# A change to a kernel

A Trainium2 kernel in Tile for eight cores. Each change is traced through the code before it is run; then its result is given, and at the end why.

## The inputs

From the reference program:

~~~python
D_MODEL = 1024
BATCH = 1
SEQ = 512
DEPTH = 1
HEAD_DIM = 64
POOL_WINDOWS = (2, 4, 8, 16)
POOL_WIDTH = D_MODEL // 4
POOL_GROUP = POOL_WIDTH // len(POOL_WINDOWS)
RWKV_WIDTH = 3 * D_MODEL // 8
RWKV_HEADS = RWKV_WIDTH // HEAD_DIM
DECAY_LORA = 64
ICLR_LORA = 64
GATE_LORA = 128
VRES_LORA = 32
RWKV_GN_EPS = 64e-5
RWKV_COLS = 3 * RWKV_WIDTH + DECAY_LORA + ICLR_LORA + GATE_LORA
MLSTM_WIDTH = D_MODEL - POOL_WIDTH - RWKV_WIDTH
MLSTM_HEADS = MLSTM_WIDTH // HEAD_DIM
MLSTM_CONV = 4
MLSTM_CHUNK = 64
MLSTM_COLS = 4 * MLSTM_WIDTH + 2 * MLSTM_HEADS
D_MIX = POOL_WIDTH + RWKV_WIDTH + MLSTM_WIDTH
D_IN = POOL_WIDTH + RWKV_COLS + MLSTM_COLS
N_EXPERTS = 32
TOP_K = 4
D_FF = D_MODEL
SWIGLU_LIMIT = 7.0
SWIGLU_ALPHA = 1.702
MOE_BLOCK = 256
LN_EPS = 1e-5
DEEPNORM_ALPHA = (2 * DEPTH) ** 0.25
DEEPNORM_BETA = (8 * DEPTH) ** -0.25
kernel_name = 'hybrid_pool_rwkv7_mlstm_moe_deepnorm'
F32 = jnp.float32
~~~

The reference program's inputs, by name, type and shape, before any split over the cores:

~~~text
x: bfloat16 [1, 512, 1024]
w_in: bfloat16 [1, 1024, 3212]
pool_w: bfloat16 [1, 4, 64, 64]
pool_scale: bfloat16 [1, 256]
rwkv_mu: bfloat16 [1, 1408]
rwkv_w0: bfloat16 [1, 384]
rwkv_w2: bfloat16 [1, 64, 384]
rwkv_a0: bfloat16 [1, 384]
rwkv_a2: bfloat16 [1, 64, 384]
rwkv_g2: bfloat16 [1, 128, 384]
rwkv_kk_scale: bfloat16 [1, 384]
rwkv_ka: bfloat16 [1, 384]
rwkv_rk: bfloat16 [1, 6, 64]
rwkv_lnx_g: bfloat16 [1, 384]
rwkv_lnx_b: bfloat16 [1, 384]
rwkv_v0: bfloat16 [0, 384]
rwkv_v1: bfloat16 [0, 1024, 32]
rwkv_v2: bfloat16 [0, 32, 384]
mlstm_conv_w: bfloat16 [1, 4, 768]
mlstm_conv_b: bfloat16 [1, 768]
mlstm_b_i: bfloat16 [1, 6]
mlstm_b_f: bfloat16 [1, 6]
mlstm_norm_g: bfloat16 [1, 384]
w_out: bfloat16 [1, 1024, 1024]
ln1_g: bfloat16 [1, 1024]
ln1_b: bfloat16 [1, 1024]
router_w: bfloat16 [1, 1024, 32]
router_b: bfloat16 [1, 32]
w_gate_up: bfloat16 [1, 32, 1024, 2048]
b_gate_up: bfloat16 [1, 32, 2048]
w_down: bfloat16 [1, 32, 1024, 1024]
b_down: bfloat16 [1, 32, 1024]
ln2_g: bfloat16 [1, 1024]
ln2_b: bfloat16 [1, 1024]
~~~

## The kernel

This version passes the check below. Parts that the changes do not touch are left out, as marked.

~~~python
import ml_dtypes
import numpy as np
import concourse.bass as bass
import concourse.tile as tile
from concourse import mybir
A = mybir.AluOpType
AF = mybir.ActivationFunctionType
F32 = mybir.dt.float32
BF = mybir.dt.bfloat16
ALPHA = 2.0 ** 0.25
CAP = 128
GROUPS = [list(range(8))]
def input_shard_spec():
    ax = ("core_a", "core_b", "hbm")
    return {
        "w_gate_up": (None, ax, None, None),
        "w_down": (None, ax, None, None),
        "b_gate_up": (None, ax, None),
    }
def _consts():
    p = np.arange(128)
    q, r = p // 64, p % 64
# ... lines 23 to 34 left out
    cols["iota"] = np.tile(np.arange(CAP)[None, :], (128, 1))
    cols["caus"] = le
    cols["rst"] = np.tile((np.arange(256) % 64 != 0)[None, :], (128, 1))
# ... lines 38 to 43 left out
    def pack(d, dt):
        off, o = {}, 0
        for k, v in d.items():
            off[k] = (o, v.shape[1])
            o += v.shape[1]
        return off, np.concatenate([np.asarray(v, np.float32) for v in d.values()], 1).astype(dt)
# ... lines 50 to 59 left out
def kernel(tc, ins, outs, dbg=None):
    nc = tc.nc
    mm = nc.tensor.matmul
    act = nc.scalar.activation
    dve, pool_e, sc = nc.vector, nc.gpsimd, nc.scalar
# ... lines 65 to 69 left out
    rc_d = nc.inline_tensor(rc, name="c_rc")
    def dump(name, ap):
        if dbg is not None and dbg.get("name") == name:
            nc.gpsimd.dma_start(out=dbg["out"](ap), in_=ap)
    ctxs = []
    def openp(name, space="sb", bufs=1, **kw):
        g = (tc.sbuf_pool if space == "sb" else tc.psum_pool)(name=name, bufs=bufs, **kw)
        ctxs.append(g)
        return g, g.__enter__()
# ... lines 79 to 82 left out
    def ps(name, dt=F32):
        return psp.tile([128, 512 if dt == F32 else 1024], dt, name=name, tag="ps")
    def bcast(ap, shape):
        return ap.to_broadcast(shape)
    cb = per.tile([128, ba.shape[1]], BF, name="cb")
    cf = per.tile([128, fa.shape[1]], F32, name="cf")
    def C(k):
        o, n = bo[k]
        return cb[:, o:o + n]
    def CF(k):
        o, n = fo[k]
        return cf[:, o:o + n]
    yall = per.tile([128, 8, 64], BF, name="yall")
    allh = per.tile([128, 4, 2, 512], BF, name="allh")
    gm = per.tile([128, 4, 4], F32, name="gm")
    hf = per.tile([128, 512], F32, name="hf")
    hb = per.tile([128, 512], BF, name="hb")
    lnp = per.tile([128, 4, 512], BF, name="lnp")
    rb = per.tile([128, 32], BF, name="rb")
    bgu_r = per.tile([64, 128], BF, name="bgu_r")
    bgu = per.tile([128, 64], F32, name="bgu")
    bgu1 = per.tile([128, 64], F32, name="bgu1")
    bdn = per.tile([32, 1024], BF, name="bdn")
    gT = per.tile([32, 64], BF, name="gT")
    prjA = wp.tile([128, 8192], BF, name="wgu", tag="wgu", bufs=6)
    prjB = wp.tile([128, 8192], BF, name="wgu", tag="wgu", bufs=6)
# ... lines 109 to 113 left out
    wo = wp.tile([128, 8, 1024], BF, name="wdn", tag="wdn", bufs=1)
    mixg, mx = openp("mix")
    tpg, tp = openp("tmp", bufs=2)
    pw = mx.tile([64, 138], BF, name="pw")
    cw = mx.tile([128, 5], BF, name="cw")
    mugd = mx.tile([128, 1], BF, name="mugd")
    bif = mx.tile([128, 2], BF, name="bif")
    rows = mx.tile([128, 3, 64], BF, name="rows")
    w2bd = mx.tile([128, 2, 128], BF, name="w2bd")
    g2 = mx.tile([128, 64], BF, name="g2")
    pwt = mx.tile([128, 2, 64], BF, name="pwt")
    psc = mx.tile([128, 2], BF, name="psc")
    rct = mx.tile([128, 2, 64], F32, name="rct")
    xr = mx.tile([128, 512], BF, name="xr")
    rwb = mx.tile([128, 8, 32], BF, name="rwb")
    lnr = mx.tile([16, 128], BF, name="lnr")
    w_in = ins["w_in"]
    ld = nc.sync.dma_start
    la = nc.scalar.dma_start
    lg_ = nc.gpsimd.dma_start
# ... lines 134 to 140 left out
    def wsl(o, n, dyn):
        src = w_in[0, :, bass.ds(h * dyn + o, n)] if dyn else w_in[0, :, o:o + n]
        return src.rearrange("(k p) n -> p k n", p=128)
    ld(out=Wh[:, :, 192:448], in_=wsl(R0 + 1152, 256, 0))
    for c0, o in ((64, R0 + 384), (0, R0), (128, R0 + 768)):
        ld(out=Wh[:, :, c0:c0 + 64], in_=wsl(o, 64, 64))
    with nc.allow_non_contiguous_dma(reason="gate columns"):
        ld(out=Wg, in_=wsl(Q0 + 1536, 12, 0))
    for i in (2, 3, 0, 1):
        ld(out=Wh[:, :, 448 + 64 * i:512 + 64 * i], in_=wsl(Q0 + 384 * i, 64, 64))
    ld(out=Wp[:], in_=wsl(0, 256, 0))
    def hsl(name):
        return ins[name][0, bass.ds(h * 64, 64)].unsqueeze(1)
    with nc.allow_non_contiguous_dma(reason="small params"):
        la(out=pw[:, 3:5], in_=ins["rwkv_mu"][0, 1152:1280].rearrange("(g c) -> c g", g=2))
        la(out=pw[:, 10:74], in_=ins["rwkv_w2"][0, :, bass.ds(h * 64, 64)])
        la(out=pw[:, 74:138], in_=ins["rwkv_a2"][0, :, bass.ds(h * 64, 64)])
        la(out=cb[:, 128:], in_=cb_d[:, 128:])
        mu3 = ins["rwkv_mu"][0, 0:1152].rearrange("(g c) -> g c", g=3)[:, bass.ds(h * 64, 64)]
        lg_(out=pw[:, 0:3], in_=mu3.rearrange("g c -> c g"))
        lg_(out=pw[:, 5:6], in_=hsl("rwkv_w0"))
        lg_(out=pw[:, 6:7], in_=hsl("rwkv_a0"))
        lg_(out=pw[:, 7:8], in_=hsl("rwkv_kk_scale"))
        lg_(out=pw[:, 8:9], in_=hsl("rwkv_ka"))
        lg_(out=pw[:, 9:10], in_=ins["rwkv_rk"][0, bass.ds(h, 1), :].rearrange("a c -> c a"))
        lg_(out=mugd[:], in_=ins["rwkv_mu"][0, 1280:1408].unsqueeze(1))
        for j, n in enumerate(("mlstm_b_i", "mlstm_b_f")):
            lg_(out=bif[:, j:j + 1], in_=ins[n][0, bass.ds(h, 1)].partition_broadcast(128))
        for j in range(2):
            lg_(out=cw[64 * j:64 * j + 64, 0:4], in_=ins["mlstm_conv_w"][0, :, bass.ds(h * 64 + 384 * j, 64)].rearrange("t c -> c t"))
            lg_(out=cw[64 * j:64 * j + 64, 4:5], in_=ins["mlstm_conv_b"][0, bass.ds(h * 64 + 384 * j, 64)].unsqueeze(1))
    def late_loads():
        ld(out=cf[:], in_=cf_d[:, :])
        for g in range(2):
            ld(out=pwt[64 * g:64 * g + 64, :, :], in_=ins["pool_w"][0, g:4:2, :, :].rearrange("j c d -> c j d"))
        ld(out=rct[:], in_=rc_d[bass.ds(pid, 1), :, :].rearrange("a p (j t) -> p (a j) t", j=2))
        with nc.allow_non_contiguous_dma(reason="small params"):
            ld(out=psc[:], in_=ins["pool_scale"][0, :].rearrange("(j c) -> c j", j=2))
        ld(out=g2[:], in_=ins["rwkv_g2"][0, :, bass.ds(h * 64, 64)])
        for j, n in enumerate(("rwkv_lnx_g", "rwkv_lnx_b", "mlstm_norm_g")):
            ld(out=rows[:, j, :], in_=ins[n][0, bass.ds(h * 64, 64)].partition_broadcast(128))
    smalls = []
    def later_loads():
        def ld(**kw):
            smalls.append(kw)
        ld(out=rwb[:], in_=ins["router_w"][0, :, :].rearrange("(k p) e -> p k e", p=128))
        for j, n in enumerate(("ln1_g", "ln1_b")):
            ld(out=lnr[8 * j:8 * j + 8, :], in_=ins[n][0, :].rearrange("(k p) -> k p", p=128))
        ld(out=rb[:], in_=ins["router_b"][0, :].partition_broadcast(128))
        for dh in range(2):
            ld(out=xr[64 * dh:64 * dh + 64, :], in_=ins["x"][0, bass.ds(pid * 64, 64), 512 * dh:512 * dh + 512])
        for j, n in enumerate(("ln1_g", "ln1_b", "ln2_g", "ln2_b")):
            for dh in range(2):
                ld(out=lnp[64 * dh:64 * dh + 64, j, :], in_=ins[n][0, 512 * dh:512 * dh + 512].partition_broadcast(64))
        ld(out=bgu_r[:], in_=ins["b_gate_up"][0, :, :].rearrange("e (b f) -> (e b) f", f=128))
        ld(out=bdn[:], in_=ins["b_down"][0, :, :])
    wgu, wdn, wld = [None] * 4, [None] * 4, []
    depth = [6]
    def wdma(out, in_):
        i = nc.sync.dma_start(out=out, in_=in_)
        if len(wld) >= 6:
            tc.add_manual_dep(i.ins, wld[-depth[0]].ins.name, mybir.DependencyInfo(mybir.DependencyClass.Sync, mybir.DependencyReason.DATA), reason="throttle")
        wld.append(i)
        if smalls:
            nc.sync.dma_start(**smalls.pop(0))
    def load_gu(e):
        wgu[e] = []
        src = ins["w_gate_up"][0, e, :, :].rearrange("(k p) (t q n) -> p k t q n", p=128, t=2, q=2)
        for q in range(2):
            t = wp.tile([128, 8192], BF, name="wgu", tag="wgu", bufs=6)
            w = t[:].rearrange("p (k t n) -> p k t n", k=8, t=2)
            wgu[e].append(w)
            for k in range(0, 8, 2):
                for t_ in range(2):
                    wdma(w[:, k:k + 2, t_, :], src[:, k:k + 2, t_, q, :])
    def load_dn(e):
        t = wp.tile([128, 8, 1024], BF, name="wdn", tag="wdn", bufs=1) if e % 2 == 0 else wp2.tile([128, 8, 1024], BF, name="wdn", tag="wdn2")
        wdn[e] = t[:]
        src = ins["w_down"][0, e, :, :].rearrange("(k p) n -> p k n", p=128)
        for k in range(0, 8, 2):
            wdma(wdn[e][:, k:k + 2, :], src[:, k:k + 2, :])
# ... lines 222 to 230 left out
    man = tc.manual_schedule(engines={mybir.EngineType.Activation})
    f2 = lambda a: a.rearrange("p a b -> p (a b)")
    ident = C("ident")
    ALL = slice(0, 128)
    Hs = [slice(0, 64), slice(64, 128)]
    def t32(name, tag=None, dt=F32):
        return mx.tile([128, 4, 64], dt, name=name, tag=tag or name)
    def bdt(name, shape):
        t = mx.tile(shape, BF, name=name)
        dve.memset(t[:], 0.0)
        return t
    dve.memset(xT[:, :, 0:16], 0.0)
    w2bd_z = dve.memset(w2bd[:], 0.0)
    Vbd, Bbd, Kbd, RKbd = (bdt(n, [128, 4, 128]) for n in ("Vbd", "Bbd", "Kbd", "RKbd"))
    ARbd = bdt("ARbd", [128, 4, 2, 128])
    eps = mx.tile([128, 4], F32, name="eps")
    for j, v in enumerate((64e-5, 1e-5, 1.0, float(15 * np.log(2.0)))):
        dve.memset(eps[:, j:j + 1], v)
    epl = per.tile([128, 1], F32, name="epl")
    cnt_ = per.tile([1, 4], mybir.dt.int32, name="cnt")
    ovf_ = per.tile([1, 1], mybir.dt.int32, name="ovf")
    dve.memset(epl[:], 1e-5)
    Va = mx.tile([128, 4, 65], BF, name="Va")
    dve.memset(Va[:, :, 64:65], 1.0)
    man.__enter__()
    nc.scalar.preload_act_table_set("exp_and_others")
    n_ev = 0
    for b in range(4):
        for kh in range(2):
            pt = ps("xt", BF)
            for k4 in range(4):
                k = kh * 4 + k4
                nc.tensor.transpose(pt[:, k4 * 128:(k4 + 1) * 128], x_sb[:, b, k * 128:(k + 1) * 128], ident)
            dst = xT[:, kh * 4:kh * 4 + 4, 16 + 128 * b:144 + 128 * b]
            src = pt[:, 0:512].rearrange("p (k t) -> p k t", k=4)
            if n_ev % 2:
                sc.copy(dst, src)
            else:
                dve.tensor_copy(dst, src)
            n_ev += 1
    pp = ps("par")
    mm(pp[:, 0:138], lhsT=C("dup")[0:64, :], rhs=pw[:], start=True, stop=True)
    par = mx.tile([128, 10], F32, name="par")
    dve.tensor_copy(par[:], pp[:, 0:10])
    for g in range(2):
        sc.copy(w2bd[Hs[g], :, Hs[g]], pp[Hs[g], 10:138].rearrange("p (j n) -> p j n", j=2))
    par2 = mx.tile([128, 10], F32, name="par2")
    dve.tensor_scalar(par2[:], par[:], -1.0, 1.0, op0=A.mult, op1=A.add)
    hpar = mx.tile([128, 10], F32, name="hpar")
    dve.tensor_scalar(hpar[:], par[:], 0.5, None, op0=A.mult)
    kab = mx.tile([128, 1], F32, name="kab")
    dve.tensor_scalar(kab[:], par[:, 8:9], -0.5, 1.0, op0=A.mult, op1=A.add)
    def win(k, s, n, w, stride=128):
        a = xT[:, k, s:s + w]
        return bass.AP(a.tensor, a.offset, [list(a.ap[0]), [stride, n], [1, w]])
    def proj_par(c0, name):
        pt = ps(name)
        v = pt[:, 0:260].rearrange("p (n w) -> p n w", n=4)
        for k in range(8):
            for q in range(2):
                mm(v[64 * q:64 * q + 64], lhsT=Wh[:, k, c0:c0 + 64], rhs=win(k, 15 + 64 * q, 4, 65), start=k == 0, stop=k == 7)
        return v
    def mix(v, i, out_list):
        t = tp.tile([128, 4, 64], F32, name="mixt", tag="mixt")
        act(t[:], v[:, :, 0:64], AF.Copy, scale=par[:, i:i + 1])
        for (o, s) in out_list:
            dve.scalar_tensor_tensor(o, v[s, :, 1:65], par2[s, i:i + 1], t[s], op0=A.mult, op1=A.add)
    wdp = proj_par(192, "wd")
    adp = proj_par(256, "ad")
    wdm = t32("wdm", dt=BF)
    mix(wdp, 3, [(wdm[:], ALL)])
    adm = t32("adm", dt=BF)
    mix(adp, 4, [(adm[:], ALL)])
    thb = t32("thb", dt=BF)
    act(thb[:], wdm[:], AF.Tanh)
    kp = proj_par(64, "k")
    zp = ps("zp")
    mm(zp[:, 256:512], lhsT=w2bd[:, 1, :], rhs=f2(adm[:]), start=True, stop=True, skip_group_check=True)
    mm(zp[:, 0:256], lhsT=w2bd[:, 0, :], rhs=f2(thb[:]), start=True, stop=True, skip_group_check=True)
    tw, ta = t32("tw"), t32("ta")
    act(f2(tw[:]), zp[:, 0:256], AF.Tanh, scale=0.5, bias=hpar[:, 5:6])
    act(f2(ta[:]), zp[:, 256:512], AF.Tanh, scale=0.5, bias=hpar[:, 6:7])
    km = t32("km")
    mix(kp, 1, [(km[:], ALL)])
    lw = t32("lw")
    cdec = -0.5 * float(np.exp(-0.5))
    dve.tensor_scalar(lw[:], tw[:], cdec, cdec, op0=A.mult, op1=A.add)
    G = t32("G")
    dve.tensor_tensor_scan(f2(G[:]), C("rst"), f2(lw[:]), 0.0, op0=A.mult, op1=A.add)
    Gm1 = t32("Gm1", "tw")
    pool_e.tensor_tensor(Gm1[:], G[:], lw[:], op=A.subtract)
    sqk = t32("sqk", dt=BF)
    act(sqk[:], km[:], AF.Square, scale=par[:, 7:8])
    rp = proj_par(0, "r")
    vp = proj_par(128, "v")
    sp_ = ps("ssum")
    mm(sp_[:, 0:256], lhsT=C("obd"), rhs=f2(sqk[:]), start=True, stop=True)
    kq = t32("kq")
    pool_e.tensor_scalar(kq[:], ta[:], hpar[:, 8:9], kab[:], op0=A.mult, op1=A.add)
    ssm = t32("ssm", "lw")
    rm = t32("rm")
    eP, eN, ePm = t32("eP"), t32("eN"), t32("ePm")
    mix(rp, 0, [(rm[:], ALL)])
    mix(vp, 2, [(Vbd[s, :, s], s) for s in Hs])
    dve.tensor_scalar(f2(ssm[:]), sp_[:, 0:256], 1e-24, None, op0=A.max)
    cwf = mx.tile([128, 5], F32, name="cwf")
    pool_e.tensor_copy(cwf[:], cw[:])
    gdp = mx.tile([128, 2], F32, name="gdp")
    pool_e.tensor_copy(gdp[:, 0:1], mugd[:])
    pool_e.tensor_scalar(gdp[:, 1:2], mugd[:], -1.0, 1.0, op0=A.mult, op1=A.add)
    sgd = mx.tile([128, 512], BF, name="sgd")
    def gate_proj(hf_):
        gp = ps("gd")
        for k in range(8):
            mm(gp[:, 0:257], lhsT=Wh[:, k, 320:448], rhs=xT[:, k, 15 + 256 * hf_:272 + 256 * hf_], start=k == 0, stop=k == 7)
        return gp
    def gate_gen(hf_):
        gp = gps[hf_]
        gt = tp.tile([128, 256], F32, name="gt", tag="mixt")
        act(gt[:], gp[:, 0:256], AF.Copy, scale=gdp[:, 0:1])
        dve.scalar_tensor_tensor(gt[:], gp[:, 1:257], gdp[:, 1:2], gt[:], op0=A.mult, op1=A.add)
        yield
        act(gt[:], gt[:], AF.Tanh, scale=0.5)
        pool_e.tensor_scalar(sgd[:, 256 * hf_:256 * hf_ + 256], gt[:], 0.5, 0.5, op0=A.mult, op1=A.add)
        yield
    QTm = mx.tile([64, 512], BF, name="QTm")
    KTm = mx.tile([64, 512], BF, name="KTm")
    def conv_proj(hf_):
        qp = ps("qk")
        for k in range(8):
            mm(qp[:, 0:259], lhsT=Wh[:, k, 448:576], rhs=xT[:, k, 13 + 256 * hf_:272 + 256 * hf_], start=k == 0, stop=k == 7)
        return qp
    def conv_gen(hf_):
        qp = qps[hf_]
        u = tp.tile([128, 256], F32, name="cu", tag="cu")
        act(u[:], qp[:, 0:256], AF.Identity, scale=cwf[:, 0:1], bias=cwf[:, 4:5])
        for i in range(1, 4):
            dve.scalar_tensor_tensor(u[:], qp[:, i:i + 256], cwf[:, i:i + 1], u[:], op0=A.mult, op1=A.add)
            if i == 2:
                yield
        yield
        eu = tp.tile([128, 256], F32, name="eu", tag="cu")
        act(eu[:], u[:], AF.Tanh, scale=0.5)
        for d, s in ((QTm, Hs[0]), (KTm, Hs[1])):
            dve.scalar_tensor_tensor(d[:, 256 * hf_:256 * hf_ + 256], eu[s], 1.0, u[s], op0=A.add, op1=A.mult)
        yield
    for g in range(2):
        pool_e.tensor_copy(Wh[:, :, 704 + g:705 + g], Wg[:, :, bass.ds(h + 6 * g, 1)])
    so = t32("so")
    gif = mx.tile([128, 2, 4], F32, name="gif")
    biff = mx.tile([128, 2], F32, name="biff")
# ... lines 382 to 399 left out
    kkn = t32("kkn")
    dve.scalar_tensor_tensor(kkn[:], km[:], par[:, 7:8], ssm[:], op0=A.mult, op1=A.mult)
    bb = t32("bb")
    dve.scalar_tensor_tensor(bb[:], ta[:], 1.0, kkn[:], op0=A.add, op1=A.mult)
    for s in Hs:
        dve.scalar_tensor_tensor(ARbd[s, :, 0, s], kkn[s], -1.0, ePm[s], op0=A.mult, op1=A.mult)
        dve.scalar_tensor_tensor(Bbd[s, :, s], bb[s], 0.5, eN[s], op0=A.mult, op1=A.mult)
    pool_e.tensor_tensor(kq[:], km[:], kq[:], op=A.mult)
    for s in Hs:
        dve.tensor_tensor(ARbd[s, :, 1, s], rm[s], eP[s], op=A.mult)
        pool_e.tensor_tensor(Kbd[s, :, s], kq[s], eN[s], op=A.mult)
    ab = mx.tile([128, 4], F32, name="ab")
# ... lines 412 to 418 left out
    for j in range(2):
        act(so[:, 2 * j:2 * j + 2, :], v3s[j][:, :, 64:128], AF.Tanh, scale=0.5)
        sc.copy(Va[:, 2 * j:2 * j + 2, 0:64], v3s[j][:, :, 0:64])
    rmk = t32("rmk", "tw")
    pool_e.tensor_scalar(rmk[:], rm[:], par[:, 9:10], None, op0=A.mult)
    for s in Hs:
        pool_e.tensor_tensor(RKbd[s, :, s], rmk[s], kq[s], op=A.mult)
    for b_ in range(4):
# ... lines 427 to 429 left out
    Yc = mx.tile([128, 4, 128], BF, name="Yc")
    nst = mx.tile([128, 2, 4, 6], F32, name="nst")
    nmv = mx.tile([128, 2, 4, 2], F32, name="nmv")
    nrs = mx.tile([128, 2, 4], F32, name="nrs")
    def stats(y, p, j):
        dve.bn_stats(nst[:, j, p, :], y)
        dve.bn_aggr(nmv[:, j, p, :], nst[:, j, p, :])
    def rstd(j, p0, p1):
        act(nrs[:, j, p0:p1], nmv[:, j, p0:p1, 1], AF.Ln, bias=eps[:, j:j + 1])
        act(nrs[:, j, p0:p1], nrs[:, j, p0:p1], AF.Exp, scale=-0.5)
    def pool_gen():
        xo = mx.tile([128, 8, 80], BF, name="xo")
        pool_e.tensor_copy(xo[:], xT[:, :, bass.ds(pid * 64, 80)])
        yield
        pu = ps("pu")
        for j in range(2):
            for k in range(8):
                mm(pu[:, 80 * j:80 * j + 80], lhsT=Wp[:, k, 128 * j:128 * j + 128], rhs=xo[:, k, :], start=k == 0, stop=k == 7, skip_group_check=True)
        u0 = mx.tile([128, 2, 80], F32, name="u0")
        sc.copy(u0[:].rearrange("p a b -> p (a b)"), pu[:, 0:160])
        s2 = mx.tile([128, 2, 80], F32, name="s2")
        s4 = mx.tile([128, 2, 80], F32, name="s4")
        s8 = mx.tile([128, 80], F32, name="s8")
        s16 = mx.tile([128, 80], F32, name="s16")
        pool_e.tensor_tensor(s2[:, :, 1:80], u0[:, :, 1:80], u0[:, :, 0:79], op=A.add)
        pool_e.tensor_tensor(s4[:, :, 3:80], s2[:, :, 3:80], s2[:, :, 1:78], op=A.add)
        yield
        pool_e.tensor_tensor(s8[:, 7:80], s4[:, 1, 7:80], s4[:, 1, 3:76], op=A.add)
        pool_e.tensor_tensor(s16[:, 15:80], s8[:, 15:80], s8[:, 7:72], op=A.add)
        dp = mx.tile([128, 2, 64], F32, name="dp")
        for j, g, srcw in ((0, 0, s2[0:64, 0, 16:80]), (0, 1, s4[64:128, 0, 16:80]), (1, 0, s8[0:64, 16:80]), (1, 1, s16[64:128, 16:80])):
            pool_e.tensor_tensor(dp[Hs[g], j, :], srcw, rct[Hs[g], j, :], op=A.mult)
        yield
        dpb = mx.tile([128, 2, 64], BF, name="dpb")
        pool_e.tensor_tensor(dpb[:], dp[:], u0[:, :, 16:80], op=A.subtract)
        pscf = mx.tile([128, 2], F32, name="pscf")
        pool_e.tensor_copy(pscf[:], psc[:])
        dpb_t[:] = [dpb, pscf]
        yield
    dpb_t = []
    def pool_fin():
        dpb, pscf = dpb_t
        py = ps("py")
        for j in range(2):
            for g in range(2):
                mm(py[Hs[g], 64 * j:64 * j + 64], lhsT=pwt[Hs[g], j, :], rhs=dpb[Hs[g], j, :], start=True, stop=True, skip_group_check=True)
        for j in range(2):
            act(yP[:, j, :], py[:, 64 * j:64 * j + 64], AF.Copy, scale=pscf[:, j:j + 1])
    yP = mx.tile([128, 2, 64], BF, name="yP")
    def ml_gen():
        lf = mx.tile([128, 4], F32, name="lf")
        dve.scalar_tensor_tensor(lf[:], gif[:, 1, :], 0.0, ab[:], op0=A.min, op1=A.subtract)
        pF = ps("pF")
        mm(pF[:, 0:4], lhsT=CF("triinc"), rhs=lf[:], start=True, stop=False, skip_group_check=True)
        for j in range(3):
            mm(pF[:, j + 1:4], lhsT=CF("onesf"), rhs=lf[:, j:j + 1].to_broadcast([128, 3 - j]), start=False, stop=j == 2, skip_group_check=True)
        yield
        Ft = mx.tile([128, 4], F32, name="Ft")
        dve.tensor_copy(Ft[:], pF[:, 0:4])
        beta = mx.tile([128, 4], F32, name="beta")
        dve.tensor_tensor(beta[:], gif[:, 0, :], Ft[:], op=A.subtract)
        dg = mx.tile([128, 4, 128], F32, name="dg", tag="t2k")
        for j in range(4):
            act(dg[:, j, :], CF("identf"), AF.Copy, scale=beta[:, j:j + 1])
        yield
        pB = ps("pB")
        for j in range(4):
            mm(pB[:, 128 * j:128 * j + 128], lhsT=CF("onesf"), rhs=dg[:, j, :], start=True, stop=True, skip_group_check=True)
        yield
        mu = mx.tile([128, 512], F32, name="mu", tag="t2kz")
        for j in range(2):
            dve.tensor_tensor_scan(mu[:, 256 * j:256 * j + 256], C("ones")[:, 0:1].to_broadcast([128, 256]), pB[:, 256 * j:256 * j + 256], mu[:, 255:256] if j else 0.0, op0=A.mult, op1=A.max)
        pU = mu
        yield
        pmt = mx.tile([128, 4], F32, name="pmt")
        ed = mx.tile([128, 4, 128], F32, name="ed", tag="t2k")
        for j in range(4):
            dve.scalar_tensor_tensor(ed[:, j, :], mu[:, 128 * j:128 * j + 128], 1.0, CF("identf"), op0=A.mult, op1=A.mult, accum_out=pmt[:, j:j + 1])
        yield
        emt = mx.tile([128, 4], F32, name="emt")
        dve.tensor_tensor(emt[:], Ft[:], pmt[:, 0:4], op=A.add)
        act(emt[:], emt[:], AF.Exp, scale=-1.0)
        Em = mx.tile([128, 4, 512], BF, name="Em")
        for j in range(4):
            dve.tensor_scalar(ed[:, j, :], pU[:, 128 * j:128 * j + 128], beta[:, j:j + 1], 0.0, op0=A.subtract, op1=A.max)
        yield
        edb = mx.tile([128, 4, 128], BF, name="edb")
        act(edb[:], ed[:], AF.Exp, scale=-1.0)
        yield
        for j in range(4):
            pool_e.tensor_tensor(Em[:, j, 128 * j:128 * j + 128], edb[:, j, :], C("caus"), op=A.mult)
            if j < 3:
                act(Em[:, j, 128 * j + 128:512], pU[:, 128 * j + 128:512], AF.Exp, scale=-1.0, bias=beta[:, j:j + 1])
                yield
        pN = ps("pN")
        for j in range(4):
            pt = ps("sc")
            n = 512 - 128 * j
            mm(pt[:, 0:n], lhsT=KTm[:, 128 * j:128 * j + 128], rhs=QTm[:, 128 * j:512], start=True, stop=True)
            yield
            dve.scalar_tensor_tensor(Em[:, j, 128 * j:512], pt[:, 0:n], 1.0 / 32.0, Em[:, j, 128 * j:512], op0=A.mult, op1=A.mult)
            yield
        for t in range(4):
            for s in range(t + 1):
                mm(pN[:, 65 * t:65 * t + 65], lhsT=Em[:, s, 128 * t:128 * t + 128], rhs=Va[:, s, :], start=(s == 0), stop=s == t, skip_group_check=True)
        n3 = pN[:, 0:260].rearrange("p (a b) -> p a b", a=4)
        yield
        dn = mx.tile([128, 4], F32, name="dn")
        act(dn[:], n3[:, :, 64], AF.Abs)
# ... lines 539 to 542 left out
        hm_t[0] = hm
        yield
        for p in range(4):
            stats(hm[:, p, :], p, 1)
        yield
        for p in range(4):
            dve.scalar_tensor_tensor(hm[:, p, :], hm[:, p, :], nmv[:, 1, p, 0:1], so[:, p, :], op0=A.subtract, op1=A.mult)
        yield
    def ml_fin():
        rstd(1, 0, 4)
        for p in range(2):
            pool_e.tensor_scalar(Yc[:, p, 64:128], hm_t[0][:, p, :], nrs[:, 1, p:p + 1], None, op0=A.mult)
    hm_t = [None]
    def side_gen():
        for g in (conv_gen(0), conv_gen(1), gate_gen(0), gate_gen(1), pool_gen()):
            yield from g
    ml, pg_ = ml_gen(), side_gen()
    def bg(n=1, which=None):
        for _ in range(n):
            try:
                next(which or ml)
            except StopIteration:
                pass
    man.__exit__(None, None, None)
    msk = cb[:, bo["mus"][0]:bo["mus"][0] + 256].unsqueeze(1)
    SB = mx.tile([128, 4, 256], BF, name="SB")
    SK = mx.tile([128, 4, 256], BF, name="SK")
# ... lines 570 to 572 left out
    N_ = tp.tile([128, 4, 128], BF, name="N_", tag="N_", bufs=1)
# ... lines 574 to 580 left out
    Vt = mx.tile([128, 4, 64], BF, name="Vt")
    Bt = mx.tile([128, 4, 128], BF, name="Bt")
    Kt = mx.tile([128, 4, 128], BF, name="Kt")
    pt = ps("vt")
    for p in range(4):
        mm(pt[:, 64 * p:64 * p + 64], lhsT=Vbd[:, p, :], rhs=C("i2"), start=True, stop=True, skip_group_check=True)
    sc.copy(f2(Vt[:]), pt[:, 0:256])
    for j in range(2):
        pt = ps("scK")
# ... lines 590 to 598 left out
    R = tp.tile([128, 4, 128], BF, name="R", tag="R")
# ... lines 600 to 602 left out
    def tmaj(T, S):
        pt = ps("tt")
        for p in range(4):
            mm(pt[:, 128 * p:128 * p + 128], lhsT=S[:, p, :], rhs=ident, start=True, stop=True, skip_group_check=True)
        sc.copy(f2(T[:]), pt[:])
    for lv in range(6):
        if lv < 5:
# ... lines 610 to 617 left out
        if lv < 5:
            nn = tp.tile([128, 2, 4, 128], BF, name="nn", tag="NN")
            sc.copy(nn[:, :, 0:2, :], pq[0][:].rearrange("p (a b c) -> p a b c", a=2, b=2))
            if lv % 2:
                sc.copy(nn[:, :, 2:4, :], pq[1][:].rearrange("p (a b c) -> p a b c", a=2, b=2))
            else:
                dve.tensor_copy(nn[:, :, 2:4, :], pq[1][:].rearrange("p (a b c) -> p a b c", a=2, b=2))
            curNT, curN = nn[:, 0], nn[:, 1]
        R = tp.tile([128, 4, 128], BF, name="R", tag="R")
# ... lines 627 to 633 left out
        if lv == 3:
# ... lines 635 to 639 left out
            PL = mx.tile([64, 8], F32, name="PL")
            dve.tensor_copy(PL[:], pL[0:64, 0:8])
            bon = mx.tile([128, 4], F32, name="bon")
            dve.tensor_copy(bon[:], pL[:, 16:20])
        if lv == 0:
            plr = ps("lnT", BF)
            nc.tensor.transpose(plr[:, 0:16], lnr[:], ident[0:16, 0:16])
            lnT = mx.tile([128, 2, 8], F32, name="lnT")
            dve.tensor_copy(lnT[:].rearrange("p a b -> p (a b)"), plr[:, 0:16])
            rwg = mx.tile([128, 8, 2, 32], F32, name="rwg")
# ... lines 650 to 661 left out
    MT = mx.tile([64, 4, 128], BF, name="MT")
    QT = mx.tile([64, 4, 128], BF, name="QT")
    St = mx.tile([64, 8, 64], BF, name="St")
    def s_terms(c):
        p, q = c // 2, c % 2
        mm(pS[0:64, 64 * c:64 * c + 64], lhsT=Bt[:, p, 64 * q:64 * q + 64], rhs=R[:, p, 64:128], start=False, stop=c == 0, skip_group_check=True)
    def s_step(c):
        p, q = c // 2, c % 2
        if c > 0:
            mm(pS[0:64, 64 * c:64 * c + 64], lhsT=MT[:, p, 64 * q:64 * q + 64], rhs=St[:, c, :], start=False, stop=True, skip_group_check=True)
        dve.tensor_scalar(St[:, c + 1, :], pS[0:64, 64 * c:64 * c + 64], PL[:, 4 * q + p:4 * q + p + 1], None, op0=A.mult)
# ... lines 673 to 679 left out
    for p in range(4):
        o = slice(128 * p, 128 * p + 128)
        mm(pM[0:64, o], lhsT=C("i2"), rhs=ident, start=True, stop=False, skip_group_check=True)
        mm(pM[0:64, o], lhsT=R[:, p, 0:64], rhs=Bt[:, p, :], start=False, stop=True, skip_group_check=True)
# ... lines 684 to 711 left out
    def y_step(c):
        p, q = c // 2, c % 2
        mm(pY[64 * q:64 * q + 64, 64 * p:64 * p + 64], lhsT=QT[:, p, 64 * q:64 * q + 64], rhs=St[:, c, :], start=False, stop=True, skip_group_check=True)
    def y_pair(p):
        y = pY[:, 64 * p:64 * p + 64]
        stats(y, p, 0)
        rstd(0, p, p + 1)
        dve.scalar_tensor_tensor(yt1[:, p, :], y, nmv[:, 0, p, 0:1], G1[:, p, :], op0=A.subtract, op1=A.mult)
        dve.scalar_tensor_tensor(Yc[:, p, 0:64], yt1[:, p, :], nrs[:, 0, p:p + 1], bv[:, p, :], op0=A.mult, op1=A.add)
# ... lines 721 to 745 left out
    OE = mybir.EngineType
    lman = tc.manual_schedule(engines={OE.PE, OE.Activation, OE.DVE})
    lman.__enter__()
    def warm(n, rhs):
        t = ps("warm")
        for _ in range(n):
            mm(t[:], lhsT=ident, rhs=rhs, start=True, stop=True, skip_group_check=True)
    pm = ps("pm")
    def out_proj(ks):
        for k in ks:
            for dh in range(2):
                l = yP[:, k, :] if k < 2 else yall[:, k - 2, :]
                mm(pm[64 * dh:64 * dh + 64, :], lhsT=l, rhs=wo[:, k, 512 * dh:512 * dh + 512], start=k == 0, stop=k == 7)
    yT = mx.tile([128, 8, 64], BF, name="yT")
# ... lines 760 to 767 left out
    rsb = mx.tile([64, 64], F32, name="rsb")
# ... lines 769 to 774 left out
    with tc.collective(replica_groups=GROUPS, shared_outs=[yall[:]], sems=1) as cc:
        inc = cc.remote_dma_broadcast_einops(yall[:], yT[:], remote_sem=cc.sems[0], rearrange="R p S f -> S p R f")
        cc.wait_inc(cc.sems[0], inc, acquire=[yall[:]])
    out_proj(range(2, 8))
    z = mx.tile([128, 512], F32, name="z", tag="t2kz")
    dve.scalar_tensor_tensor(z[:], xr[:], ALPHA, pm[:], op0=A.mult, op1=A.add)
    def ln_stats(zt, pl, name):
        st = pl.tile([128, 6], F32, name=name + "s")
        mv = pl.tile([128, 4], F32, name=name + "m")
        dve.bn_stats(st[:], zt[:])
        dve.bn_aggr(mv[:, 0:2], st[:])
        dve.scalar_tensor_tensor(mv[:, 2:3], mv[:, 0:1], mv[:, 0:1], mv[:, 1:2], op0=A.mult, op1=A.add)
        pa = ps(name + "p")
        mm(pa[:, 0:3], lhsT=CF("avg"), rhs=mv[:, 0:3], start=True, stop=True)
        ms = pl.tile([128, 4], F32, name=name + "q")
        dve.tensor_copy(ms[:, 0:3], pa[:, 0:3])
        dve.scalar_tensor_tensor(ms[:, 3:4], ms[:, 0:1], ms[:, 0:1], ms[:, 2:3], op0=A.mult, op1=A.subtract)
        nv = pl.tile([128, 2], F32, name=name + "v")
        act(nv[:, 0:1], ms[:, 3:4], AF.Ln, scale=-1.0, bias=epl[:])
        act(nv[:, 1:2], nv[:, 0:1], AF.Exp, scale=-0.5)
        return ms, nv
    pt = ps("hT")
    for j in range(4):
        nc.tensor.transpose(pt[:, 128 * j:128 * j + 128], z[:, 128 * j:128 * j + 128], CF("identf"))
    hT = mx.tile([128, 4, 128], F32, name="hT", tag="t2k")
    sc.copy(f2(hT[:]), pt[:])
    ms, nv = ln_stats(z, mx, "l1")
    plg = ps("plg")
    for dh in range(2):
        for j in range(4):
            mm(plg[0:64, 0:32], lhsT=hT[:, j, 64 * dh:64 * dh + 64], rhs=rwg[:, dh * 4 + j, 0, :], start=(dh == 0 and j == 0), stop=(dh == 1 and j == 3))
    dve.scalar_tensor_tensor(z[:], z[:], ms[:, 0:1], lnp[:, 0, :], op0=A.subtract, op1=A.mult)
    dve.scalar_tensor_tensor(hb[:], z[:], nv[:, 1:2], lnp[:, 1, :], op0=A.mult, op1=A.add)
    zb = [ps("zb") for j in range(6)]
    for j in (4, 5, 0):
        act(zb[j][:], cf[:], AF.Copy, scale=0.0)
    warm(8, cb[:, 0:512])
    with tc.collective(replica_groups=GROUPS, shared_outs=[allh[:], gm[:]], sems=2) as cc:
        def send_h(dh):
            return cc.remote_dma_broadcast_einops(allh[:, :, dh, :], hb[64 * dh:64 * dh + 64, :], remote_sem=cc.sems[0], repeat="R (p i) f -> S (R p) i f", sizes={"p": 16})
        inc = send_h(0) + send_h(1)
        lg = mx.tile([64, 32], F32, name="lg")
        dve.scalar_tensor_tensor(lg[:], rsb[:, 0:32], ms[0:64, 0:1], plg[0:64, 0:32], op0=A.mult, op1=A.add)
        dve.scalar_tensor_tensor(lg[:], lg[:], nv[0:64, 1:2], rsb[:, 32:64], op0=A.mult, op1=A.add)
        t8 = mx.tile([64, 8], F32, name="t8")
        dve.max(t8[:], lg[:])
        nm = mx.tile([64, 1], F32, name="nm")
        dve.tensor_scalar(nm[:], t8[:, 0:1], -1.0, None, op0=A.mult)
        ge = mx.tile([64, 32], F32, name="ge")
        act(ge[:], lg[:], AF.Exp, bias=nm[:])
        gs = mx.tile([64, 2], F32, name="gs")
        dve.scalar_tensor_tensor(ge[:], lg[:], t8[:, 3:4], ge[:], op0=A.is_ge, op1=A.mult, accum_out=gs[:, 0:1])
        dve.reciprocal(gs[:, 1:2], gs[:, 0:1])
        gt_ = mx.tile([64, 32], F32, name="gt_")
        gt_i = dve.tensor_scalar(gt_[:], ge[:], gs[:, 1:2], None, op0=A.mult)
        dump("gt", gt_[:])
        ig = cc.remote_dma_broadcast_einops(gm[:], gt_[:], remote_sem=cc.sems[1], rearrange="R (p i) (S e) -> S (R p) i e", sizes={"p": 16})
        pt = ps("gT")
        nc.tensor.transpose(pt[0:32, 0:64], gt_[:], CF("identf")[0:64, 0:64])
        sc.copy(gT[:], pt[0:32, 0:64])
        pt = ps("bg", BF)
        nc.tensor.transpose(pt[:, 0:64], bgu_r[:], ident[0:64, 0:64])
        dve.tensor_copy(bgu[:], pt[:, 0:64])
        dve.tensor_scalar(bgu1[:], bgu[:], 1.0, None, op0=A.add)
        dve.scalar_tensor_tensor(hf[:], z[:], nv[:, 1:2], lnp[:, 1, :], op0=A.mult, op1=A.add)
        nc.scalar.preload_act_table_set("sigmoid_and_others")
        for j in (1, 2, 3):
            act(zb[j][:], cf[:], AF.Copy, scale=0.0)
        warm(6, cb[:, 0:512])
        lman.__exit__(None, None, None)
        cc.wait_inc(cc.sems[1], ig, acquire=[gm[:]])
        cc.wait_inc(cc.sems[0], inc, acquire=[allh[:]])
    for g_ in (tpg, mixg):
        g_.__exit__(None, None, None)
# ... lines 849 to 852 left out
    tc.add_manual_dep(wld[first + 2].ins, gt_i.ins.name, mybir.DependencyInfo(mybir.DependencyClass.Sync, mybir.DependencyReason.DATA), reason="exchange first")
    _, mp = openp("moe")
    M = mp.tile([128, 4, 4], BF, name="M")
    dve.tensor_scalar(M[:], gm[:], 0.0, None, op0=A.is_gt)
    gmb = mp.tile([128, 4, 4], BF, name="gmb")
    dve.tensor_copy(gmb[:], gm[:])
    pr = ps("pr")
    f3 = lambda a: a.rearrange("p a b -> p (a b)")
    for i in range(4):
        mm(pr[:, 16:20], lhsT=C("ones"), rhs=M[:, i, :], start=i == 0, stop=i == 3, skip_group_check=True)
# ... lines 863 to 865 left out
    pos = mp.tile([128, 16], F32, name="pos")
# ... lines 867 to 873 left out
    yov = mp.tile([128, 2, 1024], BF, name="yov")
# ... lines 875 to 878 left out
    def load_reg():
        e = len(regs)
        v = pe.value_load(cnt[0:1, e:e + 1], min_val=1, max_val=CAP)
        sr = pe.shape_register(e)
        pe.move_shape([sr], [[(1, v)]])
        regs.append(sr)
    P = mp.tile([128, 4, 4, CAP], BF, name="P", tag="P")
    xe = mp.tile([128, 4, 8, CAP], BF, name="xe", tag="xe")
    PT = mp.tile([128, 4, 4, 128], BF, name="PT")
    gc = mp.tile([128, 4], F32, name="gc")
    def slots(e):
        for i in range(4):
            dve.tensor_scalar(P[:, e, i, :], C("iota"), pos[:, 4 * i + e:4 * i + e + 1], None, op0=A.is_equal)
    def gather(e):
        shp = lambda a: a.shape_from_register(regs[e])
        for dh in range(2):
            pt = zb[4 + dh]
            for j in range(4):
                for i in range(4):
                    mm(shp(pt[:, 128 * j:128 * j + 128]), lhsT=allh[:, i, dh, j * 128:j * 128 + 128], rhs=shp(P[:, e, i, :]), start=i == 0, stop=i == 3, skip_group_check=True)
            d_ = xe[:, e, 4 * dh:4 * dh + 4, :].rearrange("p a b -> p (a b)")
            if dh:
                sc.copy(d_, pt[:])
            else:
                dve.tensor_copy(d_, pt[:])
    def selt(e):
        pt = ps("ptr", BF)
        for i in range(4):
            nc.tensor.transpose(pt[:, 128 * i:128 * i + 128], P[:, e, i, :], ident)
        sc.copy(f3(PT[:, e, :, :]), pt[:, 0:512])
    def gates():
        pg2 = ps("gc")
        for e in range(4):
            for i in range(4):
                mm(pg2[:, e:e + 1], lhsT=P[:, e, i, :], rhs=gmb[:, i, e:e + 1], start=i == 0, stop=i == 3, skip_group_check=True)
        dve.tensor_copy(gc[:], pg2[:, 0:4])
    oe = mp.tile([128, 4, 1024], BF, name="oe")
    _, ep = openp("ex", bufs=2)
    acs = [None] * 4
    def gu(e, qd):
        w = wgu[e][qd]
        if qd == 0:
            acs[e] = ep.tile([128, 8, CAP], BF, name="ac", tag="ac")
        pgl, pli = zb[2 * qd], zb[2 * qd + 1]
        for t_, pt_ in enumerate((pgl, pli)):
            for u in range(4):
                for k in range(8):
                    mm(pt_[:, 128 * u:128 * u + 128].shape_from_register(regs[e]), lhsT=w[:, k, t_, 128 * u:128 * u + 128], rhs=xe[:, e, k, :].shape_from_register(regs[e]), start=k == 0, stop=k == 7, skip_group_check=True)
        g = ep.tile([128, 4, 128], F32, name="g", tag="g", bufs=1)
        l = ep.tile([128, 4, 128], F32, name="l", tag="l", bufs=1)
        lb = ep.tile([128, 4, 128], BF, name="lb", tag="lb", bufs=1)
        sg = ep.tile([128, 4, 128], F32, name="sg", tag="sg", bufs=1)
        for u in range(4):
            b = 16 * e + 4 * qd + u
            dve.tensor_scalar(g[:, u, :], pgl[:, 128 * u:128 * u + 128], bgu[:, b:b + 1], 7.0, op0=A.add, op1=A.min)
        act(sg[:], g[:], AF.Sigmoid, scale=1.702)
        for u in range(4):
            b = 16 * e + 8 + 4 * qd + u
            act(l[:, u, :], pli[:, 128 * u:128 * u + 128], AF.Identity, bias=bgu1[:, b:b + 1])
        dve.tensor_scalar(lb[:], l[:], 8.0, -6.0, op0=A.min, op1=A.max)
        gb = ep.tile([128, 4, 128], BF, name="gb", tag="gb", bufs=1)
        dve.tensor_tensor(gb[:], g[:], sg[:], op=A.mult)
        dve.tensor_tensor(acs[e][:, 4 * qd:4 * qd + 4, :], lb[:], gb[:], op=A.mult)
    oT = [None] * 4
    def down(e):
        oT[e] = ep.tile([128, 8, CAP], BF, name="oT", tag="oT", bufs=1)
        for hf_ in range(2):
            po = zb[4 + hf_]
            for n in range(4):
                c0 = 512 * hf_ + 128 * n
                for f in range(8):
                    mm(po[:, 128 * n:128 * n + 128].shape_from_register(regs[e]), lhsT=wdn[e][:, f, c0:c0 + 128], rhs=acs[e][:, f, :].shape_from_register(regs[e]), start=f == 0, stop=f == 7, skip_group_check=True)
            d_ = f3(oT[e][:, 4 * hf_:4 * hf_ + 4, :])
            if hf_:
                dve.tensor_copy(d_, po[:])
            else:
                sc.copy(d_, po[:])
    def down_t(e):
        pt = ps("oTt", BF)
        for n in range(8):
            nc.tensor.transpose(pt[:, 128 * n:128 * n + 128], oT[e][:, n, :], ident)
        act(oe[:, e, 0:512], pt[:, 0:512], AF.Copy, scale=gc[:, e:e + 1])
        if e == 3:
            dve.tensor_scalar(oe[:, e, 512:1024], pt[:, 512:1024], gc[:, e:e + 1], None, op0=A.mult)
        else:
            act(oe[:, e, 512:1024], pt[:, 512:1024], AF.Copy, scale=gc[:, e:e + 1])
    slots(0)
    load_reg()
    gather(0)
    load_reg()
    for e in range(1, 4):
        slots(e)
    pool_e.tensor_scalar(yov[:].rearrange("p a b -> p (a b)"), P[:, 0:4, :, :].rearrange("p a b c -> p (a b c)"), 0.0, None, op0=A.mult)
    gu(0, 0)
    gates()
    gather(1)
    gu(0, 1)
    load_gu(3)
    selt(0)
    selt(1)
    rov = nc.values_load(ovf[0:1, 0:1], engines=(OE.PE, OE.Activation, OE.DVE, OE.SP), min_val=0, max_val=512)
    for e in range(1, 4):
        gu(e, 0)
        if e > 1:
            down_t(e - 2)
        if e < 3:
            load_reg()
            gather(e + 1)
        gu(e, 1)
        if e == 1:
            selt(2)
            selt(3)
        down(e - 1)
        if e < 3:
            load_dn(e + 1)
    pys = {(0, 0): zb[0], (1, 0): zb[1], (2, 0): zb[2], (3, 0): zb[3], (0, 1): zb[4], (1, 1): zb[5], (2, 1): zb[0], (3, 1): zb[1]}
    def comb(i, dh, es):
        fs = slice(512 * dh, 512 * dh + 512)
        for e in es:
            mm(pys[i, dh][:], lhsT=PT[:, e, i, :], rhs=oe[:, e, fs], start=e == 0, stop=e == 3, skip_group_check=True)
# ... lines 999 to 1004 left out
    for i in (0, 1, 3):
        comb(i, 0, (2,) if i < 2 else (0, 1, 2))
    for i in range(2):
        comb(i, 1, (0, 1, 2))
    pman.__exit__(None, None, None)
    with tc.If(rov > CAP):
        xa = wp.tile([128, 8192], BF, name="wgu", tag="wgu", bufs=6)
        hTo = xa[:, 0:4096].rearrange("p (k t) -> p k t", k=8)
        aco = xa[:, 4096:8192].rearrange("p (k t) -> p k t", k=8)
        wt = wp.tile([128, 8192], BF, name="wgu", tag="wgu", bufs=6)
        w = wt[:].rearrange("p (k t n) -> p k t n", k=8, t=2)
        wd_ = wp.tile([128, 8, 1024], BF, name="wdn", tag="wdn", bufs=1)
        p0, p1 = ps("ov0"), ps("ov1")
        g = ep.tile([128, 512], F32, name="g", tag="g", bufs=1)
        l = ep.tile([128, 512], F32, name="l", tag="l", bufs=1)
        sg = ep.tile([128, 512], F32, name="sg", tag="sg", bufs=1)
        to = ep.tile([128, 2, 512], BF, name="oT", tag="oT", bufs=1)
        gov = mp.tile([128, 16], F32, name="gov")
# ... lines 1023 to 1027 left out
        for e in range(4):
            src = ins["w_gate_up"][0, e, :, :].rearrange("(k p) (t q n) -> p k t q n", p=128, t=2, q=2)
            for q in range(2):
                for k in range(8):
                    ld(out=w[:, k, :, :], in_=src[:, k, :, q, :])
                for u in range(4):
                    for t_, pt_ in enumerate((p0, p1)):
                        for k in range(8):
                            mm(pt_[:], lhsT=w[:, k, t_, 128 * u:128 * u + 128], rhs=hTo[:, k, :], start=k == 0, stop=k == 7)
# ... lines 1037 to 1043 left out
            for i in range(4):
                gv = gov[:, 4 * i + e:4 * i + e + 1]
                for dh in range(2):
                    fs = slice(512 * dh, 512 * dh + 512)
                    po = p0 if dh == 0 else p1
                    for f in range(8):
                        mm(po[:], lhsT=aco[:, f, 128 * i:128 * i + 128], rhs=wd_[:, f, fs], start=f == 0, stop=f == 7)
                    if i < 2:
                        dve.tensor_scalar(to[:, dh, :], po[:], gv, None, op0=A.mult)
                        mm(pys[i, dh][:], lhsT=ident, rhs=to[:, dh, :], start=False, stop=False, skip_group_check=True)
                    else:
                        dve.scalar_tensor_tensor(yov[:, i - 2, fs], po[:], gv, yov[:, i - 2, fs], op0=A.mult, op1=A.add)
    pman = tc.manual_schedule(engines={mybir.EngineType.PE})
    pman.__enter__()
    yp = mp.tile([128, 4, 1024], BF, name="yp", tag="xe")
    rcv = mp.tile([128, 8, 512], BF, name="rcv", tag="xe2")
    with tc.collective(replica_groups=GROUPS, shared_outs=[rcv[:]], sems=2) as cc:
        for dh in range(2):
            fs = slice(512 * dh, 512 * dh + 512)
            for i in (0, 2, 1, 3):
                comb(i, dh, (3,) if dh == 0 or i < 2 else (0, 1, 2, 3))
                if i < 2:
                    yp_i = sc.copy(yp[:, i, fs], pys[i, dh][:])
                else:
                    dve.tensor_tensor(yp[:, i, fs], pys[i, dh][:], yov[:, i - 2, fs], op=A.add)
            inc = cc.remote_dma_broadcast_einops(rcv[64 * dh:64 * dh + 64, :, :], yp[:, :, fs], remote_sem=cc.sems[dh], rearrange="R (S p) i f -> S (p i) R f", sizes={"p": 16})
        for dh in range(2):
            cc.wait_inc(cc.sems[dh], inc, acquire=[rcv[64 * dh:64 * dh + 64, :, :]])
    pz = ps("pz")
    for dh in range(2):
        mm(pz[64 * dh:64 * dh + 64, :], lhsT=gT[:], rhs=bdn[:, 512 * dh:512 * dh + 512], start=True, stop=False, skip_group_check=True)
    pd = ps("pd")
    for r in range(10):
        mm(pd[:], lhsT=ident, rhs=oe[:, r % 4, 0:512], start=True, stop=True, skip_group_check=True)
    for r in range(8):
        mm(pz[:], lhsT=ident, rhs=rcv[:, r, :], start=False, stop=r == 7, skip_group_check=True)
    pman.__exit__(None, None, None)
    man = tc.manual_schedule(engines={mybir.EngineType.Activation})
    man.__enter__()
    pl_i = nc.scalar.preload_act_table_set("natural_log_exp_and_others")
    tc.add_manual_dep(pl_i.ins, yp_i.ins.name, mybir.DependencyInfo(mybir.DependencyClass.Sync, mybir.DependencyReason.DATA), reason="table after the last sums")
    z2 = mp.tile([128, 512], F32, name="z2", tag="P")
    dve.scalar_tensor_tensor(z2[:], hf[:], ALPHA, pz[:], op0=A.mult, op1=A.add)
    ob = mp.tile([128, 512], BF, name="ob")
    ms, nv = ln_stats(z2, mp, "l2")
    man.__exit__(None, None, None)
    dve.scalar_tensor_tensor(z2[:], z2[:], ms[:, 0:1], lnp[:, 2, :], op0=A.subtract, op1=A.mult)
    dve.scalar_tensor_tensor(ob[:], z2[:], nv[:, 1:2], lnp[:, 3, :], op0=A.mult, op1=A.add)
    fin = mp.tile([128, 8, 512], BF, name="fin", tag="xe")
    with tc.collective(replica_groups=GROUPS, shared_outs=[fin[:]], sems=2) as cc:
        for dh in range(2):
            s_ = slice(64 * dh, 64 * dh + 64)
            inc = cc.remote_dma_broadcast_einops(fin[s_], ob[s_], remote_sem=cc.sems[dh], repeat="R p f -> S p R f")
        for dh in range(2):
            s_ = slice(64 * dh, 64 * dh + 64)
            cc.wait_inc(cc.sems[dh], inc, acquire=[fin[s_]])
            o_ = outs[0][0, :, 512 * dh:512 * dh + 512].rearrange("(r t) f -> t r f", r=8)
            (nc.sync if dh else nc.scalar).dma_start(out=o_, in_=fin[s_])
    for g_ in reversed(ctxs):
        g_.__exit__(None, None, None)
~~~

## The check

Each version is built for the chip and then run in the instruction-level simulator with its race detector on. The run must end, and the outputs must be finite and agree with the reference within bounds. A version can fail by a data race, a semaphore race, a deadlock, NaN or inf, wrong values, a read of memory that it has not written, or a refusal by the build. The simulator fills memory that was never written with NaN and refuses most reads of bytes that still belong to an earlier tile. Tile gives a tile its slot at its first write; tiles of one tag take their slots in the order in which the code first writes them, while other ready work may be reordered; a deadlock over slots is found when the kernel is built.

## Change 1, to the kernel above

~~~diff
--- before.py
+++ after.py
@@ -268,18 +268,6 @@
             else:
                 dve.tensor_copy(dst, src)
             n_ev += 1
-    pp = ps("par")
-    mm(pp[:, 0:138], lhsT=C("dup")[0:64, :], rhs=pw[:], start=True, stop=True)
-    par = mx.tile([128, 10], F32, name="par")
-    dve.tensor_copy(par[:], pp[:, 0:10])
-    for g in range(2):
-        sc.copy(w2bd[Hs[g], :, Hs[g]], pp[Hs[g], 10:138].rearrange("p (j n) -> p j n", j=2))
-    par2 = mx.tile([128, 10], F32, name="par2")
-    dve.tensor_scalar(par2[:], par[:], -1.0, 1.0, op0=A.mult, op1=A.add)
-    hpar = mx.tile([128, 10], F32, name="hpar")
-    dve.tensor_scalar(hpar[:], par[:], 0.5, None, op0=A.mult)
-    kab = mx.tile([128, 1], F32, name="kab")
-    dve.tensor_scalar(kab[:], par[:, 8:9], -0.5, 1.0, op0=A.mult, op1=A.add)
     def win(k, s, n, w, stride=128):
         a = xT[:, k, s:s + w]
         return bass.AP(a.tensor, a.offset, [list(a.ap[0]), [stride, n], [1, w]])
@@ -297,6 +285,18 @@
             dve.scalar_tensor_tensor(o, v[s, :, 1:65], par2[s, i:i + 1], t[s], op0=A.mult, op1=A.add)
     wdp = proj_par(192, "wd")
     adp = proj_par(256, "ad")
+    pp = ps("par")
+    mm(pp[:, 0:138], lhsT=C("dup")[0:64, :], rhs=pw[:], start=True, stop=True)
+    par = mx.tile([128, 10], F32, name="par")
+    dve.tensor_copy(par[:], pp[:, 0:10])
+    for g in range(2):
+        sc.copy(w2bd[Hs[g], :, Hs[g]], pp[Hs[g], 10:138].rearrange("p (j n) -> p j n", j=2))
+    par2 = mx.tile([128, 10], F32, name="par2")
+    dve.tensor_scalar(par2[:], par[:], -1.0, 1.0, op0=A.mult, op1=A.add)
+    hpar = mx.tile([128, 10], F32, name="hpar")
+    dve.tensor_scalar(hpar[:], par[:], 0.5, None, op0=A.mult)
+    kab = mx.tile([128, 1], F32, name="kab")
+    dve.tensor_scalar(kab[:], par[:, 8:9], -0.5, 1.0, op0=A.mult, op1=A.add)
     wdm = t32("wdm", dt=BF)
     mix(wdp, 3, [(wdm[:], ALL)])
     adm = t32("adm", dt=BF)
@@ -491,6 +491,7 @@
         dg = mx.tile([128, 4, 128], F32, name="dg", tag="t2k")
         for j in range(4):
             act(dg[:, j, :], CF("identf"), AF.Copy, scale=beta[:, j:j + 1])
+        yield
         yield
         pB = ps("pB")
         for j in range(4):
@@ -966,11 +967,11 @@
     load_reg()
     gather(0)
     load_reg()
+    gu(0, 0)
     for e in range(1, 4):
         slots(e)
-    pool_e.tensor_scalar(yov[:].rearrange("p a b -> p (a b)"), P[:, 0:4, :, :].rearrange("p a b c -> p (a b c)"), 0.0, None, op0=A.mult)
-    gu(0, 0)
     gates()
+    pool_e.tensor_scalar(yov[:].rearrange("p a b -> p (a b)"), P[:].rearrange("p a b c -> p (a b c)"), 0.0, None, op0=A.mult)
     gather(1)
     gu(0, 1)
     load_gu(3)
@@ -1087,17 +1088,20 @@
     ob = mp.tile([128, 512], BF, name="ob")
     ms, nv = ln_stats(z2, mp, "l2")
     man.__exit__(None, None, None)
-    dve.scalar_tensor_tensor(z2[:], z2[:], ms[:, 0:1], lnp[:, 2, :], op0=A.subtract, op1=A.mult)
-    dve.scalar_tensor_tensor(ob[:], z2[:], nv[:, 1:2], lnp[:, 3, :], op0=A.mult, op1=A.add)
     fin = mp.tile([128, 8, 512], BF, name="fin", tag="xe")
-    with tc.collective(replica_groups=GROUPS, shared_outs=[fin[:]], sems=2) as cc:
-        for dh in range(2):
-            s_ = slice(64 * dh, 64 * dh + 64)
-            inc = cc.remote_dma_broadcast_einops(fin[s_], ob[s_], remote_sem=cc.sems[dh], repeat="R p f -> S p R f")
-        for dh in range(2):
-            s_ = slice(64 * dh, 64 * dh + 64)
-            cc.wait_inc(cc.sems[dh], inc, acquire=[fin[s_]])
-            o_ = outs[0][0, :, 512 * dh:512 * dh + 512].rearrange("(r t) f -> t r f", r=8)
-            (nc.sync if dh else nc.scalar).dma_start(out=o_, in_=fin[s_])
+    with tc.collective(replica_groups=GROUPS, shared_outs=[fin[:]], sems=4) as cc:
+        dve.scalar_tensor_tensor(z2[:], z2[:], ms[:, 0:1], lnp[:, 2, :], op0=A.subtract, op1=A.mult)
+        pcs = [(c, dh) for c in range(2) for dh in range(2)]
+        ap = lambda t, c, dh: t[64 * dh:64 * dh + 64, 256 * c:256 * c + 256]
+        for n, (c, dh) in enumerate(pcs):
+            if dh == 0:
+                cs_ = slice(256 * c, 256 * c + 256)
+                dve.scalar_tensor_tensor(ob[:, cs_], z2[:, cs_], nv[:, 1:2], lnp[:, 3, cs_], op0=A.mult, op1=A.add)
+            inc = cc.remote_dma_broadcast_einops(fin[64 * dh:64 * dh + 64, :, 256 * c:256 * c + 256], ap(ob, c, dh), remote_sem=cc.sems[n], repeat="R p f -> S p R f")
+        for n, (c, dh) in enumerate(pcs):
+            f_ = fin[64 * dh:64 * dh + 64, :, 256 * c:256 * c + 256]
+            cc.wait_inc(cc.sems[n], inc, acquire=[f_])
+            o_ = outs[0][0, :, 512 * dh + 256 * c:512 * dh + 256 * c + 256].rearrange("(r t) f -> t r f", r=8)
+            (nc.sync if dh else nc.scalar).dma_start(out=o_, in_=f_)
     for g_ in reversed(ctxs):
         g_.__exit__(None, None, None)
~~~

### Trace

1. The hunks in order.
   - 1a/1b: the `pp`, `par`, `w2bd` copy, `par2`, `hpar`, `kab` block moves below `proj_par(192, "wd")` and `proj_par(256, "ad")`. It touches PSUM tag "ps" and SBUF tiles `par`, `par2`, `hpar`, `kab`, `w2bd`.
   - 2: a second `yield` in `ml_gen`, between the `dg` writes and `pB`.
   - 3: `gu(0, 0)` moves above `slots(1..3)`; the `yov` product moves below `gates()` and reads `P[:]` in place of `P[:, 0:4, :, :]`.
   - 4: the last exchange goes from two pieces of 64 x 512 to four of 64 x 256, with `sems=4`. The two final DVE operations move into the collective, and the second is split by columns.

2. Hunk 1, names. Does anything use `par` before it exists? `mix` names `par` and `par2` in its body, but it is a closure that looks them up when called; its first call is `mix(wdp, 3, ...)`, after the moved block. `proj_par` uses `Wh`, `win` and `ps` only. The first reads of `w2bd` as an operand (`lhsT=w2bd[:, 1, :]`), of `hpar` (`bias=hpar[:, 5:6]`) and of `kab` (in `kq`) all come later. Each name has its writer first.

3. Hunk 1, slots and order. First writes on "ps" change from xt x8, par, wd, ad, k, zp to xt x8, wd, ad, par, k, zp. Can this starve? The pool's buffer count is left out, but later six `zb` tiles are live while `ps("gT")` and `ps("bg")` are written, so there are at least seven slots. When `par` is first written, wd and ad are held and wait for `mix`, which needs `par`; that is three live tiles. The xt tiles are released by copies that depend on none of these. With `k` and `zp` added, at most five of these are live. No cycle forms.
   The Activation order, which is manual here, was xt copies, two `w2bd` copies, then the `mix` activations; `proj_par` adds no ACT instruction, so that sequence stands. Both DVE and ACT read the `pp` bank, and colliding reads are an error on PSUM; both reads are ordinary tracked accesses to one tile, which Tile serializes by bank.

4. Hunk 2. What is split? `dg` (tag "t2k") is filled by four activations, then two resumptions pass before `pB` is written. Neither resumption emits an instruction, so within `ml_gen` the data order is unchanged: `dg` before `pB`, `pB` before `mu`, and `ed` takes over "t2k" after `pB` has read `dg`. No PSUM tile of `ml_gen` is held across the new point: `pF` has been read into `Ft` and `pB` does not exist yet.
   The rest of the generator lands one resumption later among the main code. Could its final step be left unrun, or its "ps" tiles meet too many others? The calls of `bg` that advance it, and any drain before `ml_fin`, are in left-out lines. `bg` swallows `StopIteration`, so surplus calls would be harmless, but the count cannot be formed. This stays an uncertainty with no printed fault.

5. Hunk 3, the PE side. Emission is now gather(0), load_reg, gu(0,0), slots 1..3, gates, yov, gather(1). `slots` has only DVE instructions and `yov` is on GpSimd, so the PE sequence remains gather(0), value_load, gu(0,0), gates, gather(1). `gu(0, 0)` reads `wgu[0][0]`, `xe[:, 0, ...]` and `regs[0]`; `gather(0)` wrote all eight k blocks of `xe` for expert 0 and the first `load_reg` made `regs[0]`. Its outputs `zb[0]` and `zb[1]` were written in full by the zeroing activations, so columns past the register count are defined. `gather(1)` has `regs[1]` and `P[:, 1]`, both made before it.

6. Hunk 3, DVE. Now `gu`'s clamp, `lb`, `gb` and `acs` operations precede slots 1..3 in emission. Can DVE be waiting for a matmul that waits for these slots? The matmuls of `gu(0, 0)` need expert 0 only, and the Sigmoid needs `g` only. `gates` needs all four slots, and stands after `gu` on PE. The waits run DVE(gu) on PE(gu), then PE(gates) on DVE(slots): a chain, which ends.

7. Hunk 3, `yov`. `P` is `[128, 4, 4, CAP]`, so `P[:]` is the same range as `P[:, 0:4, :, :]`: 4 * 4 * 128 = 2048 elements, equal to `yov`'s 2 * 1024. Expert 0 is written by `slots(0)` and 1 to 3 by the loop, all before the product; no byte of `P` is unwritten, so 0.0 times it is finite. The operands are in SBUF, legal for GpSimd. `yov` is next used in the overflow branch and in the last sums, both later. `z2` takes tag "P" far below, after these readers.

8. Hunk 4, the source columns. `pcs` is (0,0), (0,1), (1,0), (1,1). Trip 0: `dh == 0`, so `ob[:, 0:256]` is written on all 128 partitions, then `ob[0:64, 0:256]` is sent with `sems[0]`. Trip 1 sends `ob[64:128, 0:256]` with `sems[1]`, already written. Trip 2 writes `ob[:, 256:512]` and sends the low half with `sems[2]`; trip 3 sends `ob[64:128, 256:512]` with `sems[3]`. Every source is written before its send. The trip 2 write is in other columns than the sends in flight. `z2` is scaled in place before the loop, `nv` and `ms` are already made, and `lnp[:, 3, cs_]` matches 256 columns.

9. Hunk 4, semaphores. Could one wait be met by another piece's increments? Piece n increments `cc.sems[n]` and only its wait reads it; four pieces, four semaphores, one wait each. The Trainium skill, under DMA: Bandwidth & Descriptors, warns that transfers in flight sharing a semaphore can satisfy a wait early; here no two pieces share one. The `inc` used in all four waits is the last call's, and all calls have source [64, 256], destination [64, 8, 256] and the same pattern, so the amount is the same. The skill gives 256 semaphores on the core, of which some are reserved; two more in this collective is small growth.

10. Hunk 4, destination and output. Piece (c, dh) fills `fin[64dh:64dh+64, r, 256c:256c+256]` from core r. The four pieces are disjoint and cover 128 x 8 x 512. Each wait acquires exactly the `f_` that the following DMA reads. For (1,1), output columns are 512 + 256 = 768 to 1023, tokens 64r + t: where `ob[64+t, 256+f]` of core r belongs. For (0,0) they are 0 to 255. The output slice is [64, 8, 256] on both sides with a contiguous last dimension.

11. Hunk 4, the buffer `fin`. It shares tag "xe" with `yp`. Is `yp` still being sent when a peer writes `fin`? `fin` is named in `shared_outs`, and its slot still follows the tracked accesses of `yp`; local DVE work after entry neither writes `fin` nor waits for it. All sends are issued before any wait, so no core withholds a piece that a peer awaits.

12. Weighing. The moved reads have their writers, the PE order of hunk 3 is kept, and the four exchange pieces have separate semaphores, equal sizes and matching columns. The riskiest new access is the peer's write of `fin` pieces followed by the output DMA; `cc.wait_inc(cc.sems[n], inc, acquire=[f_])` closes it. What remains open is the shifted resumption count of `ml_gen` in unseen lines. The forecast is that the version passes.

Verdict before the run: it passes the check (chance of passing: 84 in 100).

### Result

The version passed the check.

## Why change 1 passed

A near version read memory that it had not written, or went out of bounds:

~~~text
concourse.bass_interp.WorkerFailure: Worker process crashed during simulation: 1 (exit code 1), 2 (exit code 1), 3 (exit code 1), 4 (exit code 1), 5 (exit code 1), 6 (exit code 1), 7 (exit code 1), 8 (exit code 1)
Worker 1 raised RuntimeError: Attempt to read data for sbuf tensor xe_1258 (id: 172) accessed memory that's potentially conflicting with
- so_474 (line 237, id: 80)
- gif_475 (line 380, id: 81)
- biff_476 (line 381, id: 82)
- kkn_554 (line 237, 
~~~

From that version to this one:

~~~diff
--- before.py
+++ after.py
@@ -968,9 +968,9 @@
     gather(0)
     load_reg()
-    pool_e.tensor_scalar(yov[:].rearrange("p a b -> p (a b)"), xe[:, 0:2, :, :].rearrange("p a b c -> p (a b c)"), 0.0, None, op0=A.mult)
     gu(0, 0)
     for e in range(1, 4):
         slots(e)
     gates()
+    pool_e.tensor_scalar(yov[:].rearrange("p a b -> p (a b)"), P[:].rearrange("p a b c -> p (a b c)"), 0.0, None, op0=A.mult)
     gather(1)
     gu(0, 1)
~~~

The place most easily broken is the zeroing of `yov`, a product with 0.0 that needs a source whose every byte is already written. In this version the source is `P[:]`. `slots(0)` fills expert 0, and `for e in range(1, 4): slots(e)` fills experts 1 to 3 for i = 0 to 3 over all CAP columns; the `yov` line comes after both, so all 2048 elements are written and finite.

The near version read `xe[:, 0:2, :, :]` just after the second `load_reg()`. Only `gather(0)` had run, so `xe[:, 1]` was unwritten: its writer, `gather(1)`, comes later. The message names `xe_1258` as conflicting with `so_474`, `gif_475`, `biff_476` and `kkn_554`, tiles of the closed `mix` pool whose bytes lie there. The rule is the checker's: most reads of bytes that still belong to an earlier tile are refused, this one among them.

The four-piece exchange holds as well: piece n has `cc.sems[n]` alone. `cc.wait_inc` executes nothing itself; it makes later accesses of `f_` await the count, and the output DMA reads exactly that `f_`.

On a chip. No chip run of this version is shown, and a pass in the simulator leaves that open.

The trace in hindsight. The forecast was right. Step 7 decided it: `P` is complete before the product. Steps 8 to 10 close the exchange.

Step 3 is right in "at least seven slots" but false in its reason. A tile takes its slot at its first write, and `zb[1]` to `zb[3]` are first written after `gT` and `bg`, so only `zb[4]`, `zb[5]` and `zb[0]` of the six are live there. Seven is shown a little later: all six are live when `warm(6, cb[:, 0:512])` writes its tile, and they are still in use when `ps("gc")` and `ps("ptr", BF)` are written. Five live tiles therefore fit.

Step 4 is false in "Neither resumption emits an instruction": only the resumption after the first of the two yields emits nothing, and the one after the second writes `pB`. The data order that it states still holds. Step 4 also rested on left-out `bg` calls; the pass settles that doubt for the simulator.

To carry over. When a zero fill is made by multiplying another tile by 0.0, check that every slice of that source is written, under that tile, before the product in program order.
